# A change to a kernel

A Trainium2 kernel in raw Bass. Each change is traced through the code before it is run; then its result is given, and at the end why.

## The inputs

From the reference program:

~~~python
D_MODEL = 1024
BATCH = 1
SEQ = 512
DEPTH = 1
NORM_EPS = 1e-6
N_MOD = 6
RW_HEADS = 8
RW_HEAD_DIM = 64
RW_WIDTH = RW_HEADS * RW_HEAD_DIM
RW_DECAY_LORA = 64
RW_AAA_LORA = 64
RW_GATE_LORA = 128
RW_GN_EPS = 64e-5
RW_COLS = 3 * RW_WIDTH + RW_DECAY_LORA + RW_AAA_LORA + RW_GATE_LORA
NSA_HEADS = 8
NSA_KV_GROUPS = 2
NSA_HPG = NSA_HEADS // NSA_KV_GROUPS
NSA_HEAD_DIM = 64
NSA_WIDTH = NSA_HEADS * NSA_HEAD_DIM
NSA_KV_WIDTH = NSA_KV_GROUPS * NSA_HEAD_DIM
NSA_N_BRANCH = 3
NSA_COLS = NSA_WIDTH + 6 * NSA_KV_WIDTH + NSA_N_BRANCH * NSA_HEADS
CMP_LEN = 32
CMP_STRIDE = 16
CMP_RATIO = CMP_LEN // CMP_STRIDE
CMP_HIDDEN = 256
SEL_BLK = 64
SEL_RATIO = SEL_BLK // CMP_STRIDE
SEL_TOPN = 16
WINDOW = 512
Q_BLK = 128
ROPE_THETA = 10000.0
MASK_NEG = -1e30
SEL_FORCE = 1e9
N_BRANCHES = 2
MERGE_COLS = N_BRANCHES * D_MODEL
IN_COLS = RW_COLS + NSA_COLS + MERGE_COLS
N_EXPERT_GROUPS = 4
EXPERTS_PER_GROUP = 8
N_EXPERTS = N_EXPERT_GROUPS * EXPERTS_PER_GROUP
~~~

The reference program's inputs, by name, type and shape:

~~~text
x: float32 [1, 512, 1024]
c: float32 [1, 1024]
w_ada: float32 [1, 1024, 6144]
b_ada: float32 [1, 6144]
norm_mix_g: float32 [1, 1024]
w_in: float32 [1, 1024, 5144]
rwkv_mu: float32 [1, 1792]
rwkv_w0: float32 [1, 512]
rwkv_w2: float32 [1, 64, 512]
rwkv_a0: float32 [1, 512]
rwkv_a2: float32 [1, 64, 512]
rwkv_g2: float32 [1, 128, 512]
rwkv_kk: float32 [1, 512]
rwkv_ka: float32 [1, 512]
rwkv_rk: float32 [1, 8, 64]
rwkv_ln_w: float32 [1, 512]
rwkv_ln_b: float32 [1, 512]
cmp_pe_k: float32 [1, 32, 64]
cmp_w1_k: float32 [1, 2048, 256]
cmp_w2_k: float32 [1, 256, 64]
cmp_pe_v: float32 [1, 32, 64]
cmp_w1_v: float32 [1, 2048, 256]
cmp_w2_v: float32 [1, 256, 64]
p_rwkv: float32 [1, 512, 1024]
p_nsa: float32 [1, 512, 1024]
w_out: float32 [1, 1024, 1024]
norm_ffn_g: float32 [1, 1024]
w_router_grp: float32 [1, 1024, 4]
b_router_grp: float32 [1, 4]
w_router_exp: float32 [1, 1024, 32]
b_router_exp: float32 [1, 32]
moe_w_gate: float32 [1, 32, 1024, 512]
moe_w_up: float32 [1, 32, 1024, 512]
moe_w_down: float32 [1, 32, 512, 1024]
norm_final_g: float32 [1024]
~~~

## The kernel

This version passes the check below. Parts that the changes do not touch are left out, as marked.

~~~python
from contextlib import ExitStack
import numpy as np
import concourse.bass as bass
from concourse import mybir
P = 128
D = 1024
T = 512
NT = T // P
KD = D // P
RW = 512
HEADS = 8
HD = 64
CT = RW // P
RW_COLS = 3 * RW + 64 + 64 + 128
ZT_TILES = RW_COLS // P
NSA0 = RW_COLS
GATE0 = NSA0 + 512 + 6 * 128 + 24
IN_COLS = GATE0 + 2 * D
# ... lines 19 to 23 left out
HALF = P // 2
NPAIR = E // 2
OVER = 2 * T // HALF - 1
NBLK = NPAIR + OVER
# ... lines 28 to 33 stand in the diff
I32 = mybir.dt.int32
U32 = mybir.dt.uint32
ALU = mybir.AluOpType
ACT = mybir.ActivationFunctionType
AX = mybir.AxisListType.X
def constants():
# ... lines 40 to 42 left out
    parts["ident"] = np.eye(P)
# ... lines 44 to 56 left out
    parts["ones"] = np.ones((P, P))
# ... lines 58 to 84 left out
def stream_units(A):
    ada = A["w_ada"][0].rearrange("(p k) n -> p k n", k=KD)
    win = A["w_in"][0].rearrange("(p k) n -> p k n", k=KD)
    units = []
    def ada_unit(u):
        units.append((f"ada{u}", [(0, P, (KD, 512), ada[:, :, 512 * u:512 * u + 512])]))
# ... lines 91 to 120 left out
def build(nc, A, out):
    consts_np, at, NC = constants()
    units = stream_units(A)
    index = {name: n for n, (name, _) in enumerate(units)}
# ... lines 125 to 127 left out
    for n, (_, parts) in enumerate(units):
# ... lines 129 to 134 left out
    with ExitStack() as top:
        stage_sems = []
        def sem(name):
            stage_sems.append(nc.alloc_semaphore(name))
            return stage_sems[-1]
# ... lines 140 to 143 left out
        def alloc(ctx, name, shape, dt=F32):
            return ctx.enter_context(nc.sbuf_tensor(name, shape, dt))
# ... lines 146 to 152 left out
        mod = sb("mod", [P, 6, D])
        ps = top.enter_context(nc.psum_tensor("ps", [P, 8, 512], F32))
# ... lines 155 to 157 left out
        def C(name):
            a, b = at[name]
            return cst[:, a:b]
        unit_in = [nc.alloc_semaphore(f"unit_in{s}") for s in range(R)]
        unit_free = [nc.alloc_semaphore(f"unit_free{s}") for s in range(R)]
        s_const = sem("s_const")
        def ring_slot(s_):
            return ring[:, s_, :] if s_ < RP else more[0][:, s_ - RP, :]
        def slot(name, k, n):
            return ring_slot(where[index[name]])[:, 0:k * n].rearrange("p (k n) -> p k n", k=k)
        def need(eng, name):
            n = index[name]
            eng.wait_ge(unit_in[where[n]], arrived[n])
        def give_back(eng, name):
            eng.sem_inc(unit_free[where[index[name]]], 1)
        def load_units(eng, first, last):
            for n in range(first, last):
                if turn_of[n]:
                    eng.wait_ge(unit_free[where[n]], turn_of[n])
                for p0, np_, (k, w), src in units[n][1]:
                    eng.dma_start(ring_slot(where[n])[p0:p0 + np_, 0:k * w].rearrange("p (k n) -> p k n", k=k), src)\
                       .then_inc(unit_in[where[n]], 16)
# ... lines 180 to 189 left out
        def norm_mod(ctx, tag, src, u, uT, g_row, junk, shift, scale, keep_rows):
            s_sq, s_sc, s_rt, s_u, s_uT, s_ev, s_row = (sem(f"{tag}_{x}") for x in
                                                      ("sq", "sc", "rt", "u", "uT", "ev", "row"))
            gs = g_row
            ss = alloc(ctx, f"{tag}_ss", [P, NT])
            ms = alloc(ctx, f"{tag}_ms", [P, NT])
            rt = alloc(ctx, f"{tag}_rt", [P, NT])
            rs = alloc(ctx, f"{tag}_rs", [P, NT])
            def square(eng, i):
                if i:
                    eng.wait_ge(s_sq, i)
                eng.activation(junk, src[:, i, :], ACT.Square, accum_out=ss[:, i:i + 1]).then_inc(s_sq, 1)
            def mean(eng, a, b):
                eng.wait_ge(s_sq, b)
                eng.tensor_scalar(ms[:, a:b], ss[:, a:b], 1.0 / D, 1e-6, ALU.mult, ALU.add).then_inc(s_sc, b - a)
            def root(eng, a, b):
                eng.wait_ge(s_sc, b)
                eng.activation(rt[:, a:b], ms[:, a:b], ACT.Sqrt).then_inc(s_rt, b - a)
            def gain(eng, link):
                link(eng.scalar_tensor_tensor(gs[:, :], mod[:, scale, :], 1.0, gs[:, :], ALU.add, ALU.mult))
            def rows(eng, link, i):
                eng.wait_ge(s_rt, i + 1)
                link(eng.reciprocal(rs[:, i:i + 1], rt[:, i:i + 1]))
# ... lines 213 to 216 left out
                link(eng.scalar_tensor_tensor(u[:, i % 2, :], src[:, i, :], rs[:, i:i + 1], gs[:, :],
                                              ALU.mult, ALU.mult))
                eng.tensor_tensor(u[:, i % 2, :], u[:, i % 2, :], mod[:, shift, :], ALU.add).then_inc(s_u, 1)
            def turned(eng, i):
                eng.wait_ge(s_u, i + 1)
                uv = u[:, i % 2, :].rearrange("t (p k) -> t k p", k=KD)
                for b in range(2):
# ... lines 224 to 226 left out
                    for k in range(4):
                        ins = eng.transpose(ps[:, n % 4, P * k:P * k + P], uv[:, 4 * b + k, :], C("ident"))
                    ins.then_inc(s_uT, 1)
            def evacuate(eng, i):
                for b in range(2):
                    eng.wait_ge(s_uT, 2 * i + b + 1)
                    eng.activation(uT[:, 4 * b:4 * b + 4, P * i:P * i + P],
                                   ps[:, (2 * i + b) % 4, :].rearrange("p (k t) -> p k t", k=4),
                                   ACT.Copy).then_inc(s_ev, 1)
# ... lines 236 to 242 left out
        zrT = alloc(mixers, "zrT", [P, ZT_TILES, T])
# ... lines 244 to 252 left out
        x = zrT[:, 0:8, :].rearrange("p (i a) n -> p i (a n)", a=2)
# ... lines 254 to 263 left out
        peT = alloc(attn, "peT", [P, 2, 16])
        stage1 = top.enter_context(ExitStack())
        crow = alloc(stage1, "crow", [P, KD])
# ... lines 267 to 279 stand in the diff
        vrep = alloc(stage1, "vrep", [P, 512])
        lora, av = lend[:, 0:T], lend[:, T:2 * T]
        spread, norms = lend[0:HEADS, 2 * T:3 * T], lend[0:HEADS, 3 * T:4 * T]
# ... lines 283 to 287 left out
        hx, h1, h2, h3 = (acc[:, 0, P * n:P * n + 4 * NCMP] for n in range(4))
        hidk = acc[:, 1, 0:4 * NCMP].rearrange("p (t g n) -> p t g n", t=2, g=2)
        hidv = vrep[:, :].rearrange("p (t g j n) -> p t g j n", t=2, g=2, j=4)
        kr = [acc[:, 1, P + 32 * n:P + 32 * n + NCMP] for n in range(2)]
        logp = alloc(stage1, "logp", [P, NT * (P + 1)])
        wtab = alloc(stage1, "wtab", [P, T])
        omka = alloc(stage1, "omka", [P, CT])
        e0s = alloc(stage1, "e0s", [P, 2, NT])
        rope_k = alloc(stage1, "rope_k", [P, 2, 128])
        kkn = bt
        sg = mod[:, 0, :].rearrange("p (b t) -> p b t", b=2)
        tmp = mod[:, 1, :].rearrange("p (b t) -> p b t", b=2)
        rT, kT_, vT = zrT[:, 0:4, :], zrT[:, 4:8, :], zrT[:, 8:12, :]
# ... lines 301 to 303 left out
        s_c, s_h, s_small = sem("s_c"), sem("s_h"), sem("s_small")
        s_csig, s_dve, s_bf, s_par, s_parT = sem("s_csig"), sem("s_dve"), sem("s_bf"), sem("s_par"), sem("s_parT")
        s_acc, s_modp, s_mod, s_zp, s_ze, s_zbz, s_shift = (sem(f"s_{x}") for x in
            "acc modp mod zp ze zbz shift".split())
        c_ld, c_pe, c_kc, c_blk, c_g1, c_th, c_h, c_kT, c_dve, c_v0 = (
            sem(f"c_{n}") for n in "ld pe kc blk g1 th h kT dve v0".split())
        s_gd = [sem(f"s_gd{n}") for n in range(2)]
        (w_ld, w_th, w_kk, w_sq, w_ss, w_lp, w_e, w_rk, w_use, w_b, w_A, w_rn, w_pool, w_job,
# ... lines 312 to 319 stand in the diff
        ztiles += [("kv", "kv", i, 0) for i in range(NT)]
        ztiles += [("gl", None, i, 0) for i in range(NT)]
        zg0 = len(ztiles)
        ztiles += [("zg", f"zg{b}{j}", i, 0) for j in range(2) for b in range(2) for i in range(NT)]
        last_of = {u: n for n, (_, u, _, _) in enumerate(ztiles) if u}
        ada_at, u = [], 4
        for _, name, _, _ in ztiles:
            ada_at.append([])
            while u < 12 and index[f"ada{u}"] < (index[name] if name else NU) + RP - 1:
# ... lines 329 to 332 left out
        jobs = [(9, "H", 0), (11, "S", 0), (12, "S", 1), (13, "S", 2), (14, "S", 3), (14, "V", 0), (15, "V", 1),
                (16, "V", 2), (16, "V", 3), (17, "W", 0), (17, "A", 0), (19, "W", 1), (19, "A", 1), (20, "B", 0),
                (21, "W", 2), (21, "A", 2), (23, "B", 1), (24, "P", 0), (27, "W", 3), (27, "A", 3), (28, "B", 2), (30, "B", 3), (39, "K", 0), (42, "K", 1), (43, "C", 0), (43, "C", 1)]
        job_at = {(kind, c): k for k, (_, kind, c) in enumerate(jobs)}
        by_act = [sum(kind in "HVWAU" for _, kind, _ in jobs[:k + 1]) for k in range(len(jobs))]
        by_dve = [sum(kind in "SBPKC" for _, kind, _ in jobs[:k + 1]) for k in range(len(jobs))]
# ... lines 339 to 343 left out
                                    ((18, 20, 22, 28), (19, 21, 23, 29), (18, 20, 22, 28)))
        with nc.Block() as block:
            @block.sync
# ... lines 347 to 356 stand in the diff
                for parity in range(2):
                    for g in range(2):
                        sp.dma_start(kc2[HD * parity:HD * parity + HD, :, g, 0:T - parity],
                                     kcvc[HD * g:HD * g + HD, :, parity:T]).then_inc(c_kc, 16)
                load_units(sp, index["w1k"], index["w1v"] + 1)
                for n in range(2):
                    sp.wait_ge(s_gd[n], 16 * 8)
# ... lines 364 to 370 stand in the diff
                for name in ("rwkv_mu", "rwkv_w0", "rwkv_a0", "rwkv_kk", "rwkv_ka"):
                    v = A[name].rearrange("a (t p) -> (a t) p", p=P)
                    pool.dma_start(parr[row:row + v.shape[0], :], v).then_inc(s_par, 16)
# ... lines 374 to 380 stand in the diff
                pool.dma_start(lora[HD:P, :], A["rwkv_a2"][0]).then_inc(w_ld, 16)
                for n, name in enumerate(("k", "v")):
                    pool.dma_start(pe_rows[:, n, :], A[f"cmp_pe_{name}"][0].rearrange("(l q) d -> l (q d)", q=2))\
# ... lines 384 to 387 left out
                    pool.dma_start(w2[:, 1, :, 32 * n:32 * n + 32],
                                   A["cmp_w2_k"][0].rearrange("(t f) d -> f t d", t=2)[:, :, 32 - 32 * n:64 - 32 * n])\
                        .then_inc(c_ld, 16)
# ... lines 391 to 397 stand in the diff
                    pool.wait_ge(w_jobD, by_dve[job_at["S", c]])
                    pool.wait_ge(w_jobA, by_act[job_at["A", c]])
                    pool.wait_ge(w_rk, c + 1)
# ... lines 401 to 404 left out
                for i in range(NT):
                    pool.wait_ge(s_ze, 21 + i)
                    for b in range(2):
                        k = kv[:, i, 256 * b:256 * b + 128].rearrange("p (h d) -> p h d", d=32)
                        kh = kv[:, i, 256 * b:256 * b + 128].rearrange("p (g c d) -> p g c d", c=2, d=32)
                        t, s_ = (rope_k[:, x_, :].rearrange("p (h d) -> p h d", d=32) for x_ in range(2))
                        th, sh = (rope_k[:, x_, :].rearrange("p (g c d) -> p g c d", c=2, d=32) for x_ in range(2))
                        cos = C("cos")[:, 32 * i:32 * i + 32].unsqueeze(1).to_broadcast([P, 4, 32])
                        sin = C("sin")[:, 32 * i:32 * i + 32].unsqueeze(1).to_broadcast([P, 4, 32])
# ... lines 414 to 420 left out
                for n in range(2):
# ... lines 422 to 428 left out
                    pool.sem_inc(c_blk, 1)
                pool.wait_ge(c_ld, 96)
            @block.scalar
            def _(act):
                act.wait_ge(s_c, 32)
# ... lines 434 to 450 stand in the diff
                    src = ps[:, n % 4, :]
                    if kind == "T" and i < ZT_TILES:
                        if nshift >= 2:
# ... lines 454 to 458 left out
                    elif kind == "T":
                        dst = kcvc[:, i - ZT_TILES, :]
                    elif kind == "gl":
                        dst, src = glog[:, i, :], ps[:, n % 4, 0:24]
                    elif kind == "zg":
# ... lines 464 to 471 left out
                    act.activation(dst, src, ACT.Sigmoid if kind == "zg" else ACT.Copy).then_inc(s_ze, 1)
# ... lines 473 to 477 left out
                    if 5 <= n < 5 + CT:
# ... lines 479 to 482 left out
                        act.activation(tmp[:, c % 2, :], kkn[:, c, :], ACT.Square).then_inc(w_sq, 1)
# ... lines 484 to 486 left out
                    if n == 13:
                        act.wait_ge(s_shift, 13)
                        act.activation(zrT[0:HD, 12, :], zrT[0:HD, 12, :], ACT.Tanh).then_inc(w_th, 1)
                    if n == 14:
                        act.wait_ge(s_shift, 14)
                        act.activation(zrT[:, 13, :], zrT[:, 13, :], ACT.Sigmoid).then_inc(w_th, 1)
                    for k, kind, c in jobs_after(n, "HVWA"):
                        act.wait_ge(w_job, k + 1)
                        if kind == "H":
                            act.activation(norms[:, :], side(k)[0:HEADS, :], ACT.Sqrt).then_inc(w_jobA, 1)
                        elif kind == "V":
                            act.activation(vt[:, :, P * c:P * c + P], side(k).rearrange("p (i d) -> p i d", i=NT),
                                           ACT.Copy).then_inc(w_jobA, 1)
                        elif kind == "W":
# ... lines 501 to 519 left out
                    for u in ada_later[n]:
                        act.wait_ge(s_modp, u + 1)
                        act.activation(mod[:, u // 2, 512 * (u % 2):512 * (u % 2) + 512], ps[:, 4 + u % 2, :],
                                       ACT.Copy).then_inc(s_mod, 1)
# ... lines 524 to 527 left out
            def _(dve):
                link = Chain(dve, s_dve)
                dve.wait_ge(s_csig, 1)
                link(dve.tensor_tensor(csil[:, :], crow[:, :], csig[:, :], ALU.mult))
                def ada(u):
                    need(dve, f"ada{u}")
                    w = slot(f"ada{u}", KD, 512)
                    a = acc[:, u % 2, :]
# ... lines 536 to 557 stand in the diff
                    dve.wait_ge(w_jobA, by_act[job_at["W", c]])
                    for i in range(NT):
                        link(dve.tensor_tensor_scan(wtab[:, P * i:P * i + P], C("ones"),
                                                    sg[:, c % 2, P * i:P * i + P], 0.0, ALU.mult, ALU.add))
# ... lines 562 to 567 left out
                    dve.sem_inc(w_lp, 1)
# ... lines 569 to 587 left out
                def compressed_hidden(k, c):
                    pp = side(k)[:, 0:4 * NCMP]
                    if c == 0:
                        dve.wait_ge(s_modp, 12)
# ... lines 592 to 595 left out
                    dve.sem_inc(w_jobD, 1)
# ... lines 597 to 608 left out
                def compressed_out(k, c):
# ... lines 610 to 612 left out
                    else:
                        link(dve.tensor_tensor(kr[0], side(k)[:, 0:NCMP], C("ccos"), ALU.mult))
                        link(dve.tensor_tensor(kr[1], side(k)[:, 32:32 + NCMP], C("csin"), ALU.mult))
                        dve.tensor_tensor(kcT[:, 0:NCMP], kr[0], kr[1], ALU.add).then_inc(w_jobD, 1)
                nshift = 0
                for n in range(len(ztiles) + 1):
                    kind, name, i, _ = ztiles[n] if n < len(ztiles) else ("end", None, 0, 0)
                    if kind == "T" and i < ZT_TILES:
# ... lines 621 to 623 left out
                        dve.scalar_tensor_tensor(zrT[:, i, :], zd, par[:, i:i + 1], z[:, 1:T + 1],
# ... lines 625 to 630 left out
                    if n == 10:
                        dve.wait_ge(w_jobA, by_act[job_at["H", 0]])
                        link(dve.tensor_scalar(norms[:, :], norms[:, :], 1e-12, None, ALU.max))
                        dve.reciprocal(norms[:, :], norms[:, :]).then_inc(w_rn, 1)
                    for k, what, c in jobs_after(n - 1, "SBPKC"):
                        dve.wait_ge(w_job, k + 1)
                        if what == "P":
# ... lines 638 to 640 left out
                            dve.sem_inc(c_pe, 1)
                        elif what == "K":
                            compressed_hidden(k, c)
                        elif what == "C":
                            compressed_out(k, c)
                        elif what == "S":
# ... lines 647 to 654 left out
                    for u in ada_at[n] if n < len(ztiles) else ():
                        ada(u)
                    if zg0 + 4 <= n < zg0 + 4 + NT:
                        m = n - zg0 - 4
                        dve.wait_ge(s_ze, 15 + m)
                        x_ = q[:, m, :].rearrange("p (h d) -> p h d", d=32)
# ... lines 661 to 663 left out
                        cos = C("cos")[:, 32 * m:32 * m + 32].unsqueeze(1).to_broadcast([P, 16, 32])
                        sin = C("sin")[:, 32 * m:32 * m + 32].unsqueeze(1).to_broadcast([P, 16, 32])
                        link(dve.tensor_tensor(t, x_, cos, ALU.mult))
                        link(dve.tensor_tensor(s_, x_, sin, ALU.mult))
                        link(dve.tensor_tensor(xh[:, :, 0, :], th[:, :, 0, :], sh[:, :, 1, :], ALU.subtract))
                        link(dve.tensor_tensor(xh[:, :, 1, :], th[:, :, 1, :], sh[:, :, 0, :], ALU.add))
            @block.tensor
            def _(pe):
                pe.wait_ge(s_const, 16)
# ... lines 673 to 687 stand in the diff
                            pe.wait_ge(w_jobD, by_dve[k - 2])
                        else:
                            pe.wait_ge(w_jobA, by_act[k - 2])
                    if kind == "S":
                        pe.wait_ge(w_rn, 1)
                        ins = pe.matmul(side(k), spread[:, P * c:P * c + P], norms[:, :], start=True, stop=True)
                    elif kind == "V":
                        pe.wait_ge(s_shift, 9 + c)
                        for i in range(NT):
                            ins = pe.transpose(side(k)[:, P * i:P * i + P], vT[:, c, P * i:P * i + P], C("ident"))
                    elif kind in "WA":
                        pe.wait_ge(w_th, 1)
                        r = slice(0, HD) if kind == "W" else slice(HD, P)
                        ins = pe.matmul(side(k), lora[r, P * c:P * c + P], zrT[r, 12, :], start=True, stop=True)
                    elif kind == "P":
                        pe.wait_ge(c_ld, 96)
                        for n_ in range(2):
                            ins = pe.transpose(side(k)[:, 16 * n_:16 * n_ + 16], pe_rows[:, n_, :], C("ident")[0:16, 0:16])
                    elif kind == "K":
                        w1 = "w1" + "kv"[c]
                        need(pe, w1)
                        pe.wait_ge(c_blk, c + 1)
                        for t in range(2):
                            for l in range(16):
                                ins = pe.matmul(side(k)[:, 2 * NCMP * t:2 * NCMP * (t + 1)],
                                                slot(w1, 16, 256)[:, l, P * t:P * t + P],
                                                blk[c][:, l, :, :].rearrange("p g n -> p (g n)"),
                                                start=(l == 0), stop=(l == 15))
                    elif kind == "C" and c == 0:
# ... lines 717 to 722 left out
                    elif kind == "C":
# ... lines 724 to 728 left out
                                                start=(t == 0), stop=(t == 1))
                    else:
                        pe.wait_ge(w_rk, c + 1)
                        for i in range(NT):
# ... lines 733 to 746 stand in the diff
                        need(pe, name)
# ... lines 748 to 753 stand in the diff
                                            start=(k == 0), stop=(k == KD - 1))
                        elif kind == "gl":
                            ins = pe.matmul(ps[:, n % 4, 0:24], uT[:, k, P * i:P * i + P], wgl[:, k, :],
                                            start=(k == 0), stop=(k == KD - 1))
                        else:
                            w = slot(name, KD, 512)[:, k, :]
                            if kind == "q":
                                w = w.rearrange("p (g j d) -> p j g d", g=2, j=4)
                            ins = pe.matmul(ps[:, n % 4, :], uT[:, k, P * i:P * i + P], w, start=(k == 0), stop=(k == KD - 1))
                    ins.then_inc(s_zp, 1)
                    if name and last_of[name] == n:
                        pe.wait_ge(s_zp, n + 1)
                        give_back(pe, name)
                    for u in ada_later[n]:
                        spread_mod(u)
                    if 6 <= n < 6 + CT:
                        c = n - 6
                        pe.wait_ge(w_sq, c + 1)
                        ins = pe.matmul(ps[0:HEADS, 6, :], C("headsums")[:, HEADS * c:HEADS * c + HEADS], tmp[:, c % 2, :],
# ... lines 773 to 776 left out
                        if c == CT - 1:
                            pe.wait_ge(w_ss, CT)
                            pe.sem_inc(w_job, 1)
                    for k, kind, c in jobs_after(n, "SVWABPKC"):
                        side_job(k, kind, c)
                        if kind == "K":
                            pe.wait_ge(w_job, k + 1)
                            give_back(pe, "w1" + "kv"[c])
        stage1.close()
# ... lines 786 to 799 left out
        (a_bf, a_qT, a_q, a_kT, a_k, a_sc, a_dve, a_cad, a_csub, a_cex, a_cp, a_cT, a_cTe, a_S, a_mx, a_ex, a_rc, a_scl, a_TR,
         a_evD, a_evA, a_PV, a_o, a_oe) = (
            sem(f"a_{n}") for n in ("bf qT q kT k sc dve cad csub cex cp cT cTe S mx ex rc scl TR "
                                    "evD evA PV o oe").split())
        items = [(j, i, b) for j in range(CT) for i in (3, 0, 2, 1) for b in range(2)]
        NI = len(items)
        GI = NI // CT
# ... lines 807 to 809 left out
        with nc.Block() as block:
            @block.sync
            def _(sp):
                load_units(sp, index["w1v"] + 1, index["wo0"])
            @block.gpsimd
            def _(pool):
                for t in range(NI):
                    j, i, _ = items[t]
# ... lines 818 to 825 left out
            def _(dve):
                link = Chain(dve, a_dve)
                dve.tensor_copy(causal_bf[:, :], C("causal")).then_inc(a_bf, 1)
                dve.tensor_copy(ident_bf[:, :], C("ident")).then_inc(a_bf, 1)
# ... lines 830 to 839 left out
                def compressed(step):
                    for g in range(2):
                        if step == 0:
# ... lines 843 to 846 left out
                            dve.sem_inc(a_cad, 1)
# ... lines 848 to 861 left out
                for t in range(NI + LAG):
# ... lines 863 to 868 left out
                    if 1 <= t <= NI:
                        dve.wait_ge(a_ex, t)
                        dve.reciprocal(rsum[:, (t - 1) % 4, :], rsum[:, (t - 1) % 4, :]).then_inc(a_rc, 1)
# ... lines 872 to 880 left out
            def _(act):
                for i in range(NT):
                    act.wait_ge(a_qT, i + 1)
                    act.activation(qT[:, :, P * i:P * i + P], ps[:, i, :].rearrange("p (j t) -> p j t", j=CT),
                                   ACT.Copy, scale=HD ** -0.5).then_inc(a_q, 1)
                for t in range(NI + LAG + 2):
# ... lines 887 to 900 left out
                    if 0 <= e < NI and e % 2 == 1:
# ... lines 902 to 904 left out
                        act.activation(probT[e % 2][:, :, 0:rows_of(e)], ps[:, 4:6, 0:rows_of(e)], ACT.Copy).then_inc(a_evA, 1)
                    if t == 7:
                        act.wait_ge(a_cT, 1)
                        act.activation(pcT[:, :, :], ps[:, 4:6, :], ACT.Copy).then_inc(a_cTe, 1)
                    o = (t - LAG - 1) // GI - 1
                    if o >= 0 and (t - LAG - 1) % GI == 0:
                        act.wait_ge(a_o, o + 1)
                        act.activation(ynT[:, o, :], ps[:, 6 + o % 2, :], ACT.Copy).then_inc(a_oe, 1)
            @block.tensor
            def _(pe):
                ident = C("ident")
# ... lines 916 to 956 left out
                def weighted(t):
                    j, i, b = items[t]
                    evicted(t)
                    first, last = t % GI == 0, t % GI == GI - 1
# ... lines 961 to 1008 left out
        q_ld, q_z, q_yc, q_sq, q_v, q_s, q_yb, q_done = (sem(f"q_{n}") for n in "ld z yc sq v s yb done".split())
# ... lines 1010 to 1042 left out
        def norm_square(act, i):
            act.wait_ge(q_yc, i + 1)
            act.activation(ysq, yc, ACT.Square).then_inc(q_sq, 1)
        def norm_root(act, i):
            act.wait_ge(q_v, i + 1)
            act.activation(hs_[:, i, :], hv[:, i, :], ACT.Sqrt).then_inc(q_s, 1)
# ... lines 1049 to 1065 left out
        g_gr, g_ge, g_ldA, g_ldP, g_xf0, g_xt0, g_x0, g_x0e, g_lm, g_t1, g_t1e, g_x, g_xe, g_xt, g_xte = (
            sem(f"g_{n}") for n in "gr ge ldA ldP xf0 xt0 x0 x0e lm t1 t1e x xe xt xte".split())
        g_t2, g_t2e, g_x2, g_x2e = (sem(f"g_{n}") for n in "t2 t2e x2 x2e".split())
        g_kb, g_kbe, g_w, g_we, g_u, g_ue, g_y, g_ye, g_s, g_se, g_dve, g_pool = (
            sem(f"g_{n}") for n in "kb kbe w we u ue y ye s se dve pool".split())
# ... lines 1071 to 1086 left out
        with nc.Block() as block:
            @block.sync
            def _(sp):
                sp.dma_start(lnw[:, :], A["rwkv_ln_w"][0].partition_broadcast(P)).then_inc(q_ld, 16)
                sp.dma_start(lnb[:, :], A["rwkv_ln_b"][0].partition_broadcast(P)).then_inc(q_ld, 16)
# ... lines 1092 to 1094 left out
            def _(pool):
                link = Chain(pool, g_pool)
                link(pool.memset(zeros[:, :], 0.0))
                pool.dma_start(y_dram[NPAIR * P:, :].rearrange("(b p) d -> p b d", p=P),
                               zeros[:, :].unsqueeze(1).to_broadcast([P, OVER, D])).then_inc(q_z, 16)
# ... lines 1100 to 1128 left out
            def _(dve):
# ... lines 1130 to 1155 left out
                def w_out(c):
# ... lines 1157 to 1160 left out
                    dve.sem_inc(g_we, 1)
                def state_out(c):
# ... lines 1163 to 1172 left out
                    dve.sem_inc(g_se, 1)
# ... lines 1174 to 1213 left out
            def _(act):
                def lower(c):
# ... lines 1216 to 1219 left out
                    act.activation(ld[c % 2][r, :, :, :], gb[c % 2][r, :, :, 1, 0:HD], ACT.Copy).then_inc(g_ldA, 1)
                lower(0)
                lower(1)
                for k in range(2):
                    for q_ in range(2):
                        act.wait_ge(g_x0, 2 * k + q_ + 1)
                        act.activation(xm[q_][:, :, :, :], wide8(2 + q_), ACT.Copy).then_inc(g_x0e, 1)
                    for n in range(1, NLV + 1):
                        for q_ in range(2):
                            act.wait_ge(g_x, nth(k, q_, n))
                            act.activation(xm[q_][:, :, :, :], wide8(2 + q_), ACT.Copy).then_inc(g_xe, 1)
                            act.wait_ge(g_xt, nth(k, q_, n))
                            if n < NLV:
                                act.activation(xt[q_][:, :, :, :], wide8(4 + q_), ACT.Copy).then_inc(g_xte, 1)
# ... lines 1234 to 1246 left out
                    for c in (2 * k, 2 * k + 1):
                        for m in range(2):
                            act.wait_ge(g_kb, 2 * c + m + 1)
                            act.activation(kb[:, m, :], ps[:, 6 + m, :], ACT.Copy).then_inc(g_kbe, 1)
                        act.wait_ge(g_u, c + 1)
                        act.activation(usb, ps[:, 2, :].rearrange("p (h d) -> p h d", h=HEADS), ACT.Copy).then_inc(g_ue, 1)
# ... lines 1253 to 1265 left out
            def _(pe):
                ident = C("ident")
# ... lines 1268 to 1404 left out
        q_g, q_fin, q_dve, q_pool = (sem(f"q_{n}") for n in "g fin dve pool".split())
        with nc.Block() as block:
            @block.gpsimd
            def _(pool):
                norm_bonus(pool, Chain(pool, q_pool), NT - 1)
            @block.scalar
            def _(act):
# ... lines 1412 to 1414 left out
            def _(dve):
# ... lines 1416 to 1430 left out
            def _(pe):
                pe.wait_ge(q_ld, 48)
                for i in range(NT):
                    pe.matmul(ps[:, i, :], zrT[:, 13, P * i:P * i + P], g2[:, :], start=True, stop=True).then_inc(q_g, 1)
# ... lines 1435 to 1446 left out
        uT = alloc(top, "uT2", [P, KD, T])
# ... lines 1448 to 1457 left out
        (m_yT, m_yTe, m_p, m_mg, m_mT, m_mTe, m_o, m_h, m_dve, m_h0, m_g, m_wr, m_lg) = (
            sem(f"m_{n}") for n in "yT yTe p mg mT mTe o h dve h0 g wr lg".split())
        m_gt = [sem(f"m_gt{n}") for n in range(2)]
# ... lines 1461 to 1492 left out
        r_a, r_b, r_e, r_oh, r_rk, r_dve, r_at, r_tab, r_sl, r_ov, r_row = (
            sem(f"r_{n}") for n in "a b e oh rk dve at tab sl ov row".split())
# ... lines 1495 to 1499 left out
        x_in = [sem(f"x_in{q_}") for q_ in range(2)]
        y_st = [sem(f"y_st{q_}") for q_ in range(2)]
        e_idx, e_xT, e_xe, e_g, e_sl, e_u, e_hd, e_hT, e_he, e_d, e_y, e_seen = (
            sem(f"e_{n}") for n in "idx xT xe g sl u hd hT he d y seen".split())
        v_ld, v_idx, v_x, v_xT, v_xe, v_g, v_sl, v_hd, v_hT, v_he, v_d, v_y, v_st, v_seen = (
            sem(f"v_{n}") for n in "ld idx x xT xe g sl hd hT he d y st seen".split())
# ... lines 1506 to 1536 left out
        def expert_done(eng, kind, b):
            for half in range(2):
                eng.sem_inc(unit_free[place_of(kind, b, half)[0]], 1)
# ... lines 1540 to 1556 left out
        f_in = [sem(f"f_in{n}") for n in range(2 * NT)]
        f_ld, f_eps, f_h, f_sq, f_rt, f_o, f_out, f_dve = (sem(f"f_{n}") for n in "ld eps h sq rt o out dve".split())
        out_t = out[0].rearrange("(i p) d -> i p d", p=P)
        with nc.Block() as block:
            @block.sync
            def _(sp):
# ... lines 1563 to 1571 left out
                sp.dma_start(rbias[:, 0:NG], A["b_router_grp"][0].partition_broadcast(P)).then_inc(m_wr, 16)
                sp.dma_start(rbias[:, NG:], A["b_router_exp"][0].partition_broadcast(P)).then_inc(m_wr, 16)
                sp.dma_start(gf, A["norm_final_g"].partition_broadcast(P)).then_inc(f_ld, 16)
# ... lines 1575 to 1584 left out
                def first():
                    sp.wait_ge(e_d, 2 * NPAIR)
                def body(v):
# ... lines 1588 to 1592 left out
                    sp.sem_inc(v_seen, 1)
# ... lines 1594 to 1602 left out
            def _(pool):
                pool.memset(eps[:, :], 1e-6).then_inc(f_eps, 1)
                pool.wait_ge(m_yTe, NT)
                pool.dma_start(grow2, A["norm_ffn_g"][0].partition_broadcast(P)).then_inc(m_g, 16)
                n2_store(pool)
                pool.wait_ge(m_g, 16)
                def gather(b, it=None):
# ... lines 1610 to 1613 left out
                    pool.sem_inc(e_seen, 1)
# ... lines 1615 to 1633 left out
                def first():
                    pool.wait_ge(e_xT, NPAIR)
                def body(v):
                    pool.tensor_copy(idx[:, 0:1], slots[:, bass.ds(v + NPAIR, 1)]).then_inc(v_idx, 1)
                    pool.wait_ge(v_idx, v + 1)
                    pool.sem_inc(v_seen, 1)
# ... lines 1640 to 1644 left out
                    pool.sem_inc(v_seen, 1)
# ... lines 1646 to 1656 left out
            def _(act):
# ... lines 1658 to 1683 left out
                def finish(b, it=None):
# ... lines 1685 to 1687 left out
                    act.activation(hdT, ps[:, 6, :].rearrange("p (j t) -> p j t", j=4), ACT.Copy).then_inc(e_he, 1)
# ... lines 1689 to 1698 left out
                def first():
# ... lines 1700 to 1706 left out
                for i in range(NT):
# ... lines 1708 to 1710 left out
                    act.activation(junk, h[:, i, :], ACT.Square, accum_out=fss[:, i:i + 1]).then_inc(f_sq, 1)
# ... lines 1712 to 1715 left out
            def _(dve):
# ... lines 1717 to 1728 left out
                dve.sem_inc(unit_free[R - 1], 1)
# ... lines 1730 to 1788 left out
                link(dve.tensor_tensor_scan(ovi[:, :], C("ones")[:, 0:E], nov[:, :], 0.0, ALU.mult, ALU.add))
# ... lines 1790 to 1807 left out
                for n in range(2 * NT):
                    TS(at_place[:, n, :], C("iota"), xq[:, n:n + 1], None, ALU.is_equal).then_inc(r_at, 1)
                link(TT(oh_blk[:, :, :], C("iota")[:, 0:NBLK].unsqueeze(1).to_broadcast([P, 2 * NT, NBLK]),
                        bq.unsqueeze(2).to_broadcast([P, 2 * NT, NBLK]), ALU.is_equal))
                TS(at_block[:, :, 0, :], oh_blk[:, :, :], C("place"), None, ALU.mult).then_inc(r_at, 1)
# ... lines 1813 to 1842 left out
                def finish(b, half, it=None):
                    n = turn(it, b)
                    for c in range(2):
# ... lines 1846 to 1850 left out
                        dve.tensor_tensor(yo[:, b % 2, 512 * c:512 * c + 512], ps[:, 2 + c, :],
                                          mod[:, 5, 512 * c:512 * c + 512], ALU.mult).then_inc(e_y, 1)
# ... lines 1853 to 1866 left out
                def first():
                    for q_ in range(2):
                        dve.wait_ge(y_st[q_], 16 * (NPAIR // 2))
                def body(v):
# ... lines 1871 to 1877 left out
                    for c in range(2):
                        dve.tensor_tensor(yo[:, 0, 512 * c:512 * c + 512], ps[:, 2 + c, :],
                                          mod[:, 5, 512 * c:512 * c + 512], ALU.mult).then_inc(v_y, 1)
# ... lines 1881 to 1900 left out
            def _(pe):
                ident = C("ident")
# ... lines 1903 to 1935 left out
                pe.sem_inc(unit_free[0], 1)
# ... lines 1937 to 2043 left out
                def first():
# ... lines 2045 to 2093 left out
~~~

## The check

Each version is built for the chip and then run in the instruction-level simulator with its race detector on. The run must end, and the outputs must be finite and agree with the reference within bounds. A version can fail by a data race, a semaphore race, a deadlock, NaN or inf, wrong values, a read of memory that it has not written, or a refusal by the build. The simulator fills memory that was never written with NaN and refuses most reads of bytes that still belong to an earlier tile.

## Change 1, to the kernel above

~~~diff
--- before.py
+++ after.py
@@ -28,6 +28,7 @@
 R = 6
 RP = 3
 SLOT = 4096
+PE_ROWS = 3
 NEG = -1e30
 F32 = mybir.dt.float32
 BF16 = mybir.dt.bfloat16
@@ -267,13 +268,15 @@
         csil = alloc(stage1, "csil", [P, KD])
         csig = alloc(stage1, "csig", [P, KD])
         bada = alloc(stage1, "bada", [12, 512])
+        bcol = alloc(stage1, "bcol", [P, 2, KD])
+        gcol = alloc(stage1, "gcol", [P, KD])
+        scol = alloc(stage1, "scol", [P, 2, KD])
+        n1s = alloc(stage1, "n1s", [P, 4, NT])
         uT = alloc(stage1, "uT", [P, KD, T])
         acc = alloc(stage1, "acc", [P, 2, 512])
         parr = alloc(stage1, "parr", [34, P])
         wgl = alloc(stage1, "wgl", [P, KD, 24])
         misc = alloc(stage1, "misc", [P, 3 * T + 2])
-        grow = misc[:, 0:D]
-        u1 = zrT[:, 8:12, :].rearrange("p (b a) n -> p b (a n)", b=2)
         zb = misc[:, 0:2 * T + 2].rearrange("p (b t) -> p b t", b=2)
         zd = misc[:, 2 * T + 2:3 * T + 2]
         gst = alloc(stage1, "gst", [P, 2, 512])
@@ -312,8 +315,8 @@
          w_jobA, w_jobD) = (
             sem(f"w_{n}") for n in "ld th kk sq ss lp e rk use b A rn pool job jobA jobD".split())
         junk1 = ps[:, 6:8, :].rearrange("p b n -> p (b n)")
-        n1_square, n1_mean, n1_root, n1_gain, n1_rows, n1_turned, n1_evacuate, _, n1_ev = norm_mod(
-            stage1, "n1", x, u1, uT, grow, junk1, 0, 1, False)
+        x_sq, x_ms, x_rt, x_rs, x_sc, x_T, x_ev, s_u1 = (sem(f"x_{n}") for n in "sq ms rt rs sc T ev u1".split())
+        xss, xms, xrt, xrs = (n1s[:, n, :] for n in range(4))
         ztiles = [("T", f"zr{t // 4}", t, P * (t % 4)) for t in range(ZT_TILES)]
         ztiles += [("q", "q", i, 0) for i in range(NT)]
         ztiles += [("T", "kcvc", ZT_TILES + t, P * t) for t in range(2)]
@@ -347,10 +350,10 @@
             def _(sp):
                 sp.dma_start(crow[:, :], A["c"][0].rearrange("(p k) -> p k", k=KD)).then_inc(s_c, 16)
                 sp.dma_start(bada[:, :], A["b_ada"].rearrange("a (u n) -> (a u) n", n=512)).then_inc(s_c, 16)
+                load_units(sp, 0, 1)
+                sp.dma_start(x, A["x"][0].rearrange("(i p) d -> p i d", p=P)).then_inc(s_h, 16)
                 sp.dma_start(cst[:, :], A["consts"][:, 0:NC]).then_inc(s_const, 16)
-                load_units(sp, 0, 2)
-                sp.dma_start(x, A["x"][0].rearrange("(i p) d -> p i d", p=P)).then_inc(s_h, 16)
-                load_units(sp, 2, index["w1k"])
+                load_units(sp, 1, index["w1k"])
                 sp.wait_ge(w_use, CT)
                 sp.wait_ge(w_b, CT)
                 sp.wait_ge(s_ze, 20)
@@ -364,7 +367,9 @@
             @block.gpsimd
             def _(pool):
                 link = Chain(pool, w_pool)
-                pool.dma_start(grow[:, :], A["norm_mix_g"][0].partition_broadcast(P)).then_inc(s_small, 16)
+                pool.dma_start(gcol[:, :], A["norm_mix_g"][0].rearrange("(p k) -> p k", k=KD)).then_inc(s_small, 16)
+                pool.dma_start(bcol[:, :, :], A["b_ada"][0, 0:2 * D].rearrange("(s p k) -> p s k", s=2, k=KD))\
+                    .then_inc(s_small, 16)
                 pool.dma_start(wgl[:, :, :], A["w_in"][0].rearrange("(p k) n -> p k n", k=KD)
                                [:, :, NSA0 + 1280:NSA0 + 1304]).then_inc(s_small, 16)
                 row = 0
@@ -374,7 +379,10 @@
                     row += v.shape[0]
                 pool.dma_start(parr[row:row + CT, :], A["rwkv_rk"][0].rearrange("(t h) d -> t (h d)", h=2))\
                     .then_inc(s_par, 16)
-                pool.wait_ge(n1_ev, 2 * NT)
+                pool.wait_ge(x_rs, 1)
+                for i in range(NT):
+                    pool.tensor_scalar(x[:, i, :], x[:, i, :], xrs[:, i:i + 1], None, ALU.mult).then_inc(x_sc, 1)
+                pool.wait_ge(x_ev, 2 * NT)
                 pool.dma_start(late[:, :], A["consts"][:, NC:NC + NL]).then_inc(w_ld, 16)
                 pool.dma_start(spread[:, :], A["consts"][0:HEADS, NC + NL:NC + NL + RW]).then_inc(w_ld, 16)
                 pool.dma_start(lora[0:HD, :], A["rwkv_w2"][0]).then_inc(w_ld, 16)
@@ -391,7 +399,7 @@
                 pool.memset(vrep[:, :], 0.0).then_inc(c_v0, 1)
                 pool.memset(kcT[:, :], 0.0).then_inc(c_v0, 1)
                 pool.memset(zb[:, :, 0:1], 0.0).then_inc(s_zbz, 1)
-                pool.wait_ge(s_small, 32)
+                pool.wait_ge(s_small, 48)
                 pool.wait_ge(s_par, 96)
                 pool.wait_ge(w_ld, 64)
                 for c in range(CT):
@@ -434,17 +442,19 @@
                 act.activation(csig[:, :], crow[:, :], ACT.Sigmoid).then_inc(s_csig, 1)
                 act.wait_ge(s_h, 16)
                 for i in range(NT):
-                    n1_square(act, i)
-                n1_root(act, 0, NT)
+                    if i:
+                        act.wait_ge(x_sq, i)
+                    act.activation(junk1, x[:, i, :], ACT.Square, accum_out=xss[:, i:i + 1]).then_inc(x_sq, 1)
+                act.wait_ge(x_ms, 1)
+                act.activation(xrt, xms, ACT.Sqrt).then_inc(x_rt, 1)
                 act.wait_ge(s_const, 16)
-                for u in range(4):
-                    act.wait_ge(s_modp, u + 1)
-                    act.activation(mod[:, u // 2, 512 * (u % 2):512 * (u % 2) + 512], ps[:, 4 + u % 2, :],
-                                   ACT.Copy).then_inc(s_mod, 1)
+                for n in range(2 * NT):
+                    i, b = n // 2, n % 2
+                    act.wait_ge(x_T, n + 1)
+                    act.activation(uT[:, 4 * b:4 * b + 4, P * i:P * i + P],
+                                   ps[:, n % 4, :].rearrange("p (k t) -> p k t", k=4), ACT.Copy).then_inc(x_ev, 1)
                 act.wait_ge(s_parT, 1)
                 act.activation(par[:, :], ps[:, 6, 0:34], ACT.Copy).then_inc(s_mod, 1)
-                for i in range(NT):
-                    n1_evacuate(act, i)
                 nshift = 0
                 for n, (kind, _, i, _) in enumerate(ztiles):
                     act.wait_ge(s_zp, n + 1)
@@ -536,22 +546,32 @@
                     if u >= 2:
                         dve.wait_ge(s_modp, u - 1)
                     link(dve.tensor_scalar(a, w[:, 0, :], csil[:, 0:1], None, ALU.mult))
-                    for k in range(1, KD):
+                    for k in range(1, KD - PE_ROWS if u == 3 else KD):
                         link(dve.scalar_tensor_tensor(a, w[:, k, :], csil[:, k:k + 1], a, ALU.mult, ALU.add))
-                    give_back(dve, f"ada{u}")
+                        if u == 1 and k == 3:
+                            dve.wait_ge(x_rt, 1)
+                            dve.reciprocal(xrs, xrt).then_inc(x_rs, 1)
+                    if u != 3:
+                        give_back(dve, f"ada{u}")
                     dve.sem_inc(s_acc, 1)
-                for u in range(4):
+                ada(0)
+                dve.wait_ge(x_sq, NT)
+                dve.tensor_scalar(xms, xss, 1.0 / D, 1e-6, ALU.mult, ALU.add).then_inc(x_ms, 1)
+                for u in range(1, 4):
                     ada(u)
-                    if u == 1:
-                        n1_mean(dve, 0, NT)
                 dve.wait_ge(s_const, 16)
                 dve.tensor_copy(ones_bf[:, :], C("ones")).then_inc(s_bf, 1)
                 dve.tensor_copy(strict_bf[:, :], C("strict")).then_inc(s_bf, 1)
-                dve.wait_ge(s_small, 32)
-                dve.wait_ge(s_mod, 4)
-                n1_gain(dve, link)
-                for i in range(NT):
-                    n1_rows(dve, link, i)
+                dve.wait_ge(s_small, 48)
+                dve.wait_ge(s_modp, 4)
+                link(dve.tensor_tensor(scol[:, :, :], ps[:, 4, 0:2 * KD].rearrange("p (s k) -> p s k", s=2), bcol[:, :, :],
+                                       ALU.add))
+                link(dve.scalar_tensor_tensor(scol[:, 1, :], scol[:, 1, :], 1.0, gcol[:, :], ALU.add, ALU.mult))
+                dve.sem_inc(s_mod, 4)
+                dve.wait_ge(x_ev, 2 * NT)
+                for k in range(KD):
+                    dve.tensor_scalar(uT[:, k, :], uT[:, k, :], scol[:, 1, k:k + 1], scol[:, 0, k:k + 1], ALU.mult, ALU.add)\
+                        .then_inc(s_u1, 1)
                 dve.wait_ge(s_mod, 5)
                 link(dve.tensor_scalar(omka[:, :], par[:, 26:30], -1.0, 1.0, ALU.mult, ALU.add))
                 def scan_and_key(c):
@@ -673,15 +693,28 @@
                 pe.wait_ge(s_c, 32)
                 def spread_mod(u):
                     pe.wait_ge(s_acc, u + 1)
-                    if 2 <= u < 4:
-                        pe.wait_ge(s_mod, u - 1)
-                    elif u == 4:
-                        pe.wait_ge(s_mod, 5)
-                    elif u > 4:
-                        pe.wait_ge(s_mod, u)
+                    pe.wait_ge(s_mod, max(u, 5))
                     pe.matmul(ps[:, 4 + u % 2, :], C("ones"), acc[:, u % 2, :], start=True, stop=False)
                     pe.matmul(ps[:, 4 + u % 2, :], C("ident")[0:12, u:u + 1].to_broadcast([12, P]), bada[:, :],
                               start=False, stop=True).then_inc(s_modp, 1)
+                def column_mod(u):
+                    r = slice(HD * (u % 2), HD * (u % 2) + HD)
+                    def column(k, lhs, rhs, first, last):
+                        return pe.matmul(ps[r, 4, KD * (u // 2) + k:KD * (u // 2) + k + 1], lhs, rhs,
+                                         start=(first and u < 2 and k == 0), stop=(last and u >= 2 and k == KD - 1))
+                    if u == 3:
+                        need(pe, "ada3")
+                        w = slot("ada3", KD, 512)
+                        for kk in range(KD - PE_ROWS, KD):
+                            for k in range(KD):
+                                column(k, w[:, kk, k::KD], csil[:, kk:kk + 1], False, False)
+                    pe.wait_ge(s_acc, u + 1)
+                    for k in range(KD):
+                        ins = column(k, acc[:, u % 2, k::KD], C("ones")[:, 0:1], True, True)
+                    ins.then_inc(s_modp, 1)
+                    if u == 3:
+                        pe.wait_ge(s_modp, 4)
+                        give_back(pe, "ada3")
                 def side_job(k, kind, c):
                     if k >= 2:
                         if jobs[k - 2][1] in "SBPKC":
@@ -733,14 +766,23 @@
                             ins = pe.matmul(side(k)[:, 2 * i:2 * i + 2], tmp[:, c % 2, P * i:P * i + P], C("headsel"),
                                             start=True, stop=True)
                     ins.then_inc(w_job, 1)
-                for u in range(4):
-                    spread_mod(u)
+                column_mod(0)
                 pe.wait_ge(s_par, 96)
+                pe.wait_ge(x_sq, NT)
                 pe.transpose(ps[:, 6, 0:34], parr[:, :], C("ident")[0:34, 0:34]).then_inc(s_parT, 1)
-                for i in range(NT):
-                    n1_turned(pe, i)
-                pe.wait_ge(n1_ev, 2 * NT)
-                pe.wait_ge(s_small, 32)
+                for n in range(2 * NT):
+                    i, b = n // 2, n % 2
+                    pe.wait_ge(x_sc, i + 1)
+                    if n >= 4:
+                        pe.wait_ge(x_ev, n - 3)
+                    xv = x[:, i, :].rearrange("t (p k) -> t k p", k=KD)
+                    for k in range(4):
+                        ins = pe.transpose(ps[:, n % 4, P * k:P * k + P], xv[:, 4 * b + k, :], C("ident"))
+                    ins.then_inc(x_T, 1)
+                for u in range(1, 4):
+                    column_mod(u)
+                pe.wait_ge(x_ev, 2 * NT)
+                pe.wait_ge(s_small, 48)
                 pe.wait_ge(s_mod, 5)
                 for n, (kind, name, i, c0) in enumerate(ztiles):
                     if name:
@@ -748,6 +790,8 @@
                     if n >= 4:
                         pe.wait_ge(s_ze, n - 3)
                     for k in range(KD):
+                        if n == 0:
+                            pe.wait_ge(s_u1, k + 1)
                         if kind == "T":
                             w = 256 if name in ("zr3", "kcvc") else 512
                             ins = pe.matmul(ps[:, n % 4, :], slot(name, KD, w)[:, k, c0:c0 + P], uT[:, k, :],
~~~

### Trace

1. Hunks in order.
- `PE_ROWS = 3` is added.
- SBUF tiles `bcol`, `gcol`, `scol`, `n1s` are added; the views `grow` and `u1` go.
- The `norm_mod` call for n1 gives way to eight `x_*` semaphores.
- sync: unit 0, then `x`, then the constants, then units 1 onward.
- gpsimd: `gcol` and `bcol` DMAs, in-place scaling of `x`, `x_ev` in place of `n1_ev`, `s_small` total 48.
- scalar: squares, root, eight evacuations into `uT`; the copies to `mod[:, 0:2]` go.
- vector: unit `ada3` stops at row 4; a reciprocal sits inside `ada(1)`; `scol` and the in-place change of `uT` come later.
- tensor: `column_mod` on bank 4, transposes taken straight from `x`, and an `s_u1` wait at n = 0.

2. Space. The four removed [P, 4] tiles are 64 bytes per partition and `n1s` is 64. `bcol` 64, `gcol` 32 and `scol` 64 add 160 bytes. The growth is small and the total cannot be formed. Semaphores go from seven for n1 to eight.

3. Does the column layout match? `uT[p, k, t]` holds x[t, 8p + k], from `rearrange("t (p k) -> t k p", k=KD)`. For u = 1, k = 3, `acc[:, 1, k::KD]` takes columns 3, 11, ..., 507, which is 64 of them. Column 8j + 3 is model index 512 + 8j + 3, so p = 64 + j. The output is `r = 64..127`, column 3 of bank 4: it agrees. For u = 2 and 3 the columns are 8 to 15, which is s = 1, the scale. `bcol` uses "(s p k) -> p s k" and `gcol` "(p k)", the same map. Then `scol[:, 1]` = (scale + bias + 1) * g and `scol[:, 0]` = shift + bias, applied as mult then add. The algebra holds.

4. Are the accumulate bits right? u = 0, k = 0 has start and clears bank 4 on quadrants 0 and 1. By the Trainium skill's PSUM page, a matmul without the flag then overwrites where the bit is clear, and bits are per quadrant and column. So k = 1..7 overwrite, and u = 2 finds columns 8..15 clear. u = 1 clears quadrants 2 and 3 only, leaving u = 0 alone. For u = 3, kk = 5 overwrites columns 8..15, kk = 6 and 7 add, and the `acc` matmuls with start False add. The DVE range for u = 3 is `range(1, 5)` after k = 0, so rows 0..4 on DVE and 5..7 on PE: eight rows, none twice. All 128 partitions of columns 0..15 are written before DVE reads `ps[:, 4, 0:2 * KD]`.

5. Operands. The [128, 64] stationary with step 8 and the [128, 1] moving operand are fp32 on 128 partitions; outputs start at partition 0 or 64, which are legal column tiles. DVE's `scol` add has one PSUM input. Pool's `tensor_scalar` touches SBUF only. No objection stands.

6. Could the chain lock? ACT squares after `s_h`. DVE runs `ada(0)`, waits `x_sq` 4, gives `x_ms`; ACT gives `x_rt`. In `ada(1)` at k = 3 DVE waits `x_rt` and gives `x_rs`; Pool, with only DMA issues before it, gives `x_sc` 1..4. PE has done `column_mod(0)` on `s_acc` 1, then transposes. Meanwhile `ada(2)` needs `s_modp` 1, already given. `ada(3)` needs `s_modp` 2, from `column_mod(1)` after the transposes; those need `x_sc` and `x_ev`. ACT evacuates n = 0..7, and PE at n = 4 waits `x_ev` 1, at n = 7 waits 4. ACT waits only `s_const` and `x_T`. No cycle.

7. Can the ring stall on `ada3`, now returned by PE? `give_back(pe, "ada3")` follows `s_acc` 4 and `s_modp` 4. Before that PE needs only units up to `ada3`, and loads queued behind are not needed. The `s_modp` 4 wait covers PE's reads of the slot and `s_acc` 4 covers DVE's, so a DMA into the slot follows both. One return per unit remains, since DVE skips u = 3.

8. Buffer `acc`: `ada(2)` waits `s_modp` 1, `ada(3)` waits 2, `ada(4)` waits 3, `ada(5)` waits 4. Each follows the last `column_mod` on that half. `csil` as moving operand at u = 3 is read after `s_acc` 3, later than its write.

9. Is `x` overwritten while ACT still squares? Pool waits `x_rs`; that follows `x_rt`, `x_ms` and `x_sq` 4. PE reads row i after `x_sc` i + 1. `zrT` shares these bytes with `x`; its writes follow matmuls issued after PE's wait for `x_ev` 8, so all transposes are finished.

10. `uT`: ACT writes, DVE waits `x_ev` 8 and rewrites each k with `s_u1`. PE at n = 0 waits `s_u1` 1..8 before each matmul, and later tiles on the same queue follow. `scol` goes through `link`, the file's chained form, before `dve.sem_inc(s_mod, 4)` and the eight reads; the body of `Chain` is not printed.

11. Banks. Bank 6: ACT's `junk1` covers 6 and 7; PE's `parr` transpose waits `x_sq` 4. Bank 4: DVE reads after `s_modp` 4, and PE's next write there is `spread_mod(4)`, which waits `s_mod` 5, hence DVE's increment of 4 after the read. Banks 0 to 3 are reused under `x_ev`, and the first ztiles follow `x_ev` 8.

12. `s_mod` is now raised by two engines: can a wait be met by the wrong one? DVE gives 4, ACT gives 1 for `par`. The first value waited for is 5, which needs both. ACT's next increment needs `s_modp` 5, from `spread_mod(4)`, itself behind `s_mod` 5. `max(u, 5)` gives 5, 5, 6, 7, as before. It is not ambiguous.

13. `s_small` has three DMAs, total 48, and all three printed waits ask 48. `mod[:, 0]` and `mod[:, 1]` lose their old contents; the printed users are `sg` and `tmp`, and `tmp` is written by Square. `misc` loses `grow`, leaving only `zb` and `zd`.

14. The Pool loads of `late` and `lora` now follow `x_ev` 8, which no longer implies that `ada3` is consumed. Where `late` and `lend` are placed is on lines left out; the printed uses show no share with `acc`, the ring, or `bcol`.

15. Weighing. No printed line leads to a failure. The riskiest new access is the shared bank 4 accumulation with DVE's read of it; the bit trace in step 4, the `s_modp` 4 wait and the `s_mod` 5 gate close it. The remaining doubt is the unseen placement in step 14. The forecast is that the version passes.

Verdict before the run: it passes the check (chance of passing: 83 in 100).

### Result

The version passed the check. It also gave the right result on a Trainium2 chip.

## Why change 1 passed

A near version failed with a data race:

~~~text
PsumBankConflict: PSUM bank conflict (core 0): PE WRITE(ps) and the earlier Activation WRITE(ps) both use PSUM bank 6, partitions 0-31, and nothing orders them: the earlier instruction is Activation instruction #5 and engine PE is only synchronized with Activation instructions through #1.
Prior Instruction I-278 : ACT Activation wait:S[x_sq]>=3 out=[dt.float32@ps_set+3072:[[4096, 128], [1, 1024]], dt.float32@n1s_set+3:[[16, 128], [1, 1]]] in=[dt.float32@zrT_set+3072:[[7168, 128], [1, 1024]], 0, 1, 0] func=ActivationFunctionType.Square  update:S[x_sq]++1
[cut]
~~~

From that version to this one:

~~~diff
--- before.py
+++ after.py
@@ -769,4 +769,5 @@
                 column_mod(0)
                 pe.wait_ge(s_par, 96)
+                pe.wait_ge(x_sq, NT)
                 pe.transpose(ps[:, 6, 0:34], parr[:, :], C("ident")[0:34, 0:34]).then_inc(s_parT, 1)
                 for n in range(2 * NT):
~~~

The place where the near version broke is PSUM bank 6. `junk1 = ps[:, 6:8, :]` is the destination of ACT's four Square activations over `x`, and PE's `pe.transpose(ps[:, 6, 0:34], parr[:, :], ...)` writes the same bank.

In the printed PE code only `pe.wait_ge(s_par, 96)`, a wait on DMAs, would otherwise stand between `column_mod(0)` and that transpose. `column_mod(0)` waits for `s_acc`, which DVE raises after `ada(0)` and before it waits for `x_sq`, so it says nothing of the squares. `pe.wait_ge(x_sq, NT)` closes the gap: `x_sq` reaches 4 only when all four squares are done.

The near version lacks exactly that line. Its message names a PE write and an earlier Activation write in bank 6, partitions 0-31. I-278 waits `x_sq` >= 3, writes 1024 elements from element 3072 of `ps` (6 × 512, the start of bank 6) and its one-element sum to `n1s_set+3`, and is thus the fourth Square. The PE instruction is cut from the message, but the parr transpose is the only printed PE write to bank 6 before PE's first wait on `x_sc`, which itself follows all four squares.

The rule comes from the message and from the Trainium skill's PSUM page: two engines on one bank and quadrant must be ordered, whatever the columns. The old code was covered because PE's waits on `s_mod` in `spread_mod` were met by ACT's copies, which come after ACT's squares in program order.

The trace in hindsight. Step 11 decided it: it names `junk1` over banks 6 and 7 and closes the bank with PE's `x_sq` wait for 4, the line whose absence the near run punishes. 



Step 6 is supported by the run ending, and steps 3 and 4 by right values in the simulator and, as reported, on the chip. Step 10 rested on the unprinted body of `Chain`, and step 14 on the unprinted placement of `late` and `lend`; the pass shows no fault there on this run. Step 15 called bank 4 riskiest; the near run shows bank 6 was the one that had failed.

To carry over. When a rewrite removes waits on a copy-back semaphore, check each PSUM bank used as a junk output for another engine's write that those waits had kept apart, as with bank 6 here.
